# A change to a kernel

A Trainium2 kernel in Tile. Each change is traced through the code before it is run; then its result is given, and at the end why.

## The inputs

From the reference program:

~~~python
D_MODEL = 1024
BATCH = 1
SEQ = 512
DEPTH = 1
GRID_W = 64
CTX_LEN = 256
RET_HEADS = 4
RET_DK = 128
RET_DV = 128
RET_CHUNK = 128
GLA_HEADS = 4
GLA_DK = 64
GLA_DV = 128
GLA_RANK = 16
GLA_TAU = 16.0
GLA_CHUNK = 64
RET_WIDTH = RET_HEADS * RET_DV
GLA_WIDTH = GLA_HEADS * GLA_DV
D_MIX = RET_WIDTH + GLA_WIDTH
D_FF = 2816
N_MOD = 9
ROPE_BASE = 10000.0
EPS = 1e-6
IN_WIDTHS = (RET_HEADS * RET_DK, RET_HEADS * RET_DK, RET_WIDTH, RET_WIDTH,
             GLA_HEADS * GLA_DK, GLA_HEADS * GLA_DK, GLA_WIDTH, GLA_WIDTH, GLA_RANK, GLA_RANK)
IN_COLS = sum(IN_WIDTHS)
IN_SPLITS = tuple(int(v) for v in np.cumsum(IN_WIDTHS)[:-1])
N_ATTN_HEADS = 8
HEAD_DIM = 64
ATTN_WIDTH = N_ATTN_HEADS * HEAD_DIM
N_RG_BLOCKS = 8
RG_WIDTH = 512
RG_BLOCK = RG_WIDTH // N_RG_BLOCKS
MIX_WIDTH = ATTN_WIDTH + RG_WIDTH
IN_COLS_2 = 3 * ATTN_WIDTH + 2 * RG_WIDTH
DILATED_PATTERNS = ((128, 1), (512, 4), (2048, 16))
BAND_BLOCK = 64
ROPE_THETA = 10000.0
CONV_WIDTH = 4
RG_C = 8.0
def setup_inputs(seed=0):
    out = dict(first_inputs(seed))
    for name, value in second_inputs(seed + 1).items():
        if name != "x":
            out[name + "_2"] = value
    return out
def setup_inputs(seed=0):
    import zlib
    import numpy as np
    out = dict(_drawn_inputs(seed))
    spreads = {}
    factors = {'norm1_w': 5.843,
     'ret_norm_w': 6.61,
     'gla_norm_w': 6.976,
     'norm3_w': 6.271,
     'rg_a_b_2': 8.0,
     'rg_x_b_2': 8.0,
     'norm_cross_g_2': 8.0,
     'norm_mem_g_2': 6.988,
     'norm_mlp_g_2': 5.491}
    for name, (base, spread) in spreads.items():
        noise = np.random.default_rng([zlib.crc32(name.encode()), seed]).standard_normal(out[name].shape)
        drawn = base * np.exp(spread * noise) if base else spread * noise
        out[name] = jnp.asarray(drawn.astype(out[name].dtype))
    for name, factor in factors.items():
        out[name] = (out[name] * factor).astype(out[name].dtype)
    return out
~~~

## The kernel

This version passes the check below. Parts that the changes do not touch are left out, as marked.

~~~python
import math
from contextlib import ExitStack
import numpy as np
import concourse.bass as bass
import concourse.tile as tile
from concourse import mybir
from concourse.masks import make_identity
from concourse._compat import with_exitstack
F32 = mybir.dt.float32
F32R = mybir.dt.float32r
I32 = mybir.dt.int32
U8 = mybir.dt.uint8
AF = mybir.ActivationFunctionType
ALU = mybir.AluOpType
P = 128
D = 1024
NK = D // P
NL = 512
NC = 256
DFF = 2816
NF = DFF // P
DFF2 = 4096
EPS = 1e-6
FFN1_GROUPS = (6, 6, 5, 5)
FFN2_GROUPS = (8, 7, 7)
# ... lines 26 to 31 stand in the diff
FIRST = 7
MOST = {"as": 2, "at": 2, "gl": 2, "gs": 2, "gx": 2, "rs": 2, "cs": 2, "ctp": 2, "rgr": 2, "rgi": 2}
LEVELS = (1, 2, 4, 8, 16, 32)
VEC = {}
_n = 0
for _name, _w in (
    ("norm1_w", 8), ("norm2_w", 8), ("norm3_w", 8), ("final_norm_w", 8),
# ... lines 39 to 46 left out
class View:
# ... lines 48 to 53 left out
    def __getitem__(self, key):
        return self._with(lambda ap: ap[key], self._probe()[key])
# ... lines 56 to 65 left out
    def bitcast(self, dtype):
        return self._with(lambda ap: ap.bitcast(dtype), self._probe())
# ... lines 68 to 72 left out
class Planned(View):
    STRETCH = 256
    def __init__(self, make, key, dtype, shape):
        n = max(1, shape[1] // self.STRETCH) if len(shape) == 2 and key[0] != "pp" else 1
        super().__init__(self, (), tuple(shape), tuple(range(n)))
        self.make, self.key, self.dtype, self.got = make, key, dtype, None
        self.keys = (key,)
        self.writer, self.readers = [None] * n, [[] for _ in range(n)]
        self.first = self.last = None
        self.left = 0
    def __getitem__(self, key):
        v = super().__getitem__(key)
        if len(self.parts) > 1 and isinstance(key, tuple) and len(key) == 2 and isinstance(key[1], slice):
            at = range(self.shape[1])[key[1]]
# ... lines 87 to 93 left out
class Engine:
    def __init__(self, plan, name, engine):
        self._plan, self._name, self._engine = plan, name, engine
    def __getattr__(self, method):
        def call(*args, **kwargs):
            self._plan.add(self._name, self._engine, method, args, kwargs)
        return call
TABLES = {
    AF.Exp: (0, 6), AF.Tanh: (0, 2, 8, 10, 11, 18), AF.Sigmoid: (2,), AF.Silu: (18,), AF.Sin: (9, 18),
    AF.Sqrt: (3,), AF.Ln: (5, 6), AF.Gelu_apprx_tanh: (11,),
}
class Plan:
    HOP = 130
    HOPS = {("PE", "ACT"): 190, ("PE", "DVE"): 190, ("DVE", "PE"): 250, ("ACT", "PE"): 250}
    CHAIN = 130
# ... lines 109 to 116 stand in the diff
        self.caps[(pool.name, tag)] = bufs - spare
        t = Planned(lambda: pool.tile(shape, dtype, tag=tag, name=name, bufs=bufs), (pool.name, tag), dtype, shape)
        if most:
            t.keys += (("kind", kind),)
            self.caps[t.keys[1]] = most
        return t
    def add(self, name, engine, method, args, kwargs):
        outs = [args[0]] + ([kwargs["accum_out"]] if "accum_out" in kwargs else [])
        outs = [x for x in outs if isinstance(x, View)]
        ins = [x for x in list(args[1:]) + [v for k, v in kwargs.items() if k != "accum_out"] if isinstance(x, View)]
        i = len(self.ops)
        deps = set()
        for x in ins:
            deps.update(x.tile.writer[p] for p in x.parts)
        for x in outs:
            for p in x.parts:
                deps.add(x.tile.writer[p])
                deps.update(x.tile.readers[p])
        for x in ins:
            for p in x.parts:
                x.tile.readers[p].append(i)
# ... lines 138 to 140 left out
        deps.discard(None)
        deps.discard(i)
        tiles = {x.tile for x in ins + outs}
        for t in tiles:
            t.left += 1
            t.last = i
            if t.first is None:
                t.first = i
        func = None
# ... lines 150 to 156 stand in the diff
        if name == "PE":
            n = cols(args[0])
            rhs = args[2] if method == "matmul" else args[1]
            if method == "matmul" and rhs.tile.dtype == F32R and n >= 256:
                self.warm = True
                return 0.422 * n
            part = 1 if args[0].shape[0] != 64 else 0.75 if n == 64 else 0.53
# ... lines 164 to 170 stand in the diff
        if name == "ACT":
            return 93 + 0.833 * n + 93 * sum(isinstance(kwargs.get(k), View) for k in ("bias", "scale", "accum_out"))
        if name == "POOL":
            return 150 + 2.1 * n
        if method == "reciprocal":
            return 60 + 6.3 * n
        if method == "tensor_tensor_reduce":
            return 330 + 1.04 * n
        pointers = sum(isinstance(x, View) and x.shape == (128, 1) for x in args[1:])
        fast = method in ("tensor_copy", "tensor_scalar", "memset") and not any(x.tile.key[0] == "pp" for x in ins)
        return 66 + (0.53 if fast else 1.04) * n + 60 * pointers
    def issue(self):
        ops, n = self.ops, len(self.ops)
        waiting = [len(o[5]) for o in ops]
        after = [[] for _ in ops]
        for i, o in enumerate(ops):
            for d in o[5]:
                after[d].append(i)
        ready = [0.0] * n
        load = {}
        for key, cap in self.caps.items():
            load[key] = np.zeros(n + 1, np.int32)
        seen = set()
        for o in ops:
            for t in o[6]:
                if t not in seen:
                    seen.add(t)
                    for key in t.keys:
                        load[key][t.first : t.last + 1] += 1
        for key, v in load.items():
            assert v.max() <= self.caps[key], f"{key}: {v.max()} tiles at once for {self.caps[key]} places"
        free = {key: [0.0] * cap for key, cap in self.caps.items()}
        engines = sorted({o[0] for o in ops})
        avail = {e: [] for e in engines}
        for i in range(n):
            if waiting[i] == 0:
                avail[ops[i][0]].append(i)
# ... lines 208 to 214 left out
        def allowed(i):
            when = 0.0
            need = {}
            for t in ops[i][6]:
                if t not in ahead:
                    for key in t.keys:
                        k, first = need.get(key, (0, 0))
                        need[key] = k + 1, max(first, t.first)
            for key, (k, first) in need.items():
                if len(free[key]) < k:
                    return None
                if first > oldest and load[key][oldest:first].max() + k > self.caps[key]:
                    return None
                when = max(when, sorted(free[key])[k - 1])
            return when
        def pick(e):
            t0, choice = None, None
            cand = []
            for i in avail[e]:
                if i > oldest + self.WINDOW:
                    continue
                w = allowed(i)
                if w is not None:
                    cand.append((max(ready[i], w, clock[e]), i))
            if not cand:
                return None
            first = min(c[0] for c in cand)
# ... lines 242 to 247 stand in the diff
            if e == "ACT":
                stay = [c for c in now if ops[c[1]][8] is None or table in ops[c[1]][8]]
                old = min(now, key=lambda c: c[1])
                if stay and not (first - ready[old[1]] > self.PATIENCE):
                    now = stay
            c = min(now, key=lambda c: c[1])
            return c
        while oldest < n:
            for e in list(stale):
                best[e] = pick(e)
# ... lines 258 to 270 stand in the diff
            start[i] = t0
            stale.add(e)
            for t in tiles:
                begins = t not in ahead
                if begins:
                    for key in t.keys:
                        free[key].remove(min(free[key]))
                        if t.first > oldest:
                            load[key][oldest : t.first] += 1
                    ahead[t] = oldest
                left[t] -= 1
                if left[t] == 0:
                    for key in t.keys:
                        free[key].append(landed + self.HOP)
                        load[key][max(oldest, ahead[t]) : t.last + 1] -= 1
                    stale.update(engines)
                elif begins:
                    stale.update(engines)
            for j in after[i]:
                waiting[j] -= 1
                same = ops[j][0] == e
                hop = (0 if e in ("SP", "PE") else self.CHAIN) if same else self.HOPS.get((e, ops[j][0]), self.HOP)
                ready[j] = max(ready[j], landed + hop)
                if waiting[j] == 0:
                    avail[ops[j][0]].append(j)
                    stale.add(ops[j][0])
# ... lines 297 to 302 left out
        for i in order:
            name, engine, method, args, kwargs, _, tiles = ops[i][:7]
            begun = {t.key for t in tiles if t.got is None}
            args = [x.real() if isinstance(x, View) else x for x in args]
            kwargs = {k: x.real() if isinstance(x, View) else x for k, x in kwargs.items()}
            ins = getattr(engine, method)(*args, **kwargs).ins
            behind = {previous[key].name for key in (name, *begun) if key in previous}
# ... lines 310 to 316 left out
def tile_two_blocks(ctx: ExitStack, tc: tile.TileContext, a: dict, out: bass.AP, dbg=None):
    nc = tc.nc
    dbg = dbg or {}
    plan = Plan(tc)
    V, S_, G, T = (plan.engine(x, y) for x, y in (("DVE", nc.vector), ("ACT", nc.scalar), ("POOL", nc.gpsimd), ("PE", nc.tensor)))
    sync = plan.engine("SP", nc.sync)
    cp = ctx.enter_context(tc.tile_pool(name="cp", bufs=1))
    wp = ctx.enter_context(tc.tile_pool(name="wp", bufs=2))
    sp = ctx.enter_context(tc.tile_pool(name="sp", bufs=SLOTS))
    tp = ctx.enter_context(tc.tile_pool(name="tp", bufs=2))
    pp = ctx.enter_context(tc.tile_pool(name="pp", bufs=8, space=bass.MemoryType.PSUM))
    counter = [0]
    def fresh(base):
        counter[0] += 1
        return f"{base}_{counter[0]}"
    def slot(base="s"):
        return plan.tile(sp, [P, 512], F32, "s", fresh(base), SLOTS)
    def slotr(base="r"):
        return plan.tile(sp, [P, 512], F32R, "s", fresh(base), SLOTS)
# ... lines 336 to 339 left out
    def bank(base="p"):
        return plan.tile(pp, [P, 512], F32, "ps", fresh(base), 8, 0, base, MOST.get(base, 0))
    def wide4(base="w4"):
        return plan.tile(tp, [P, 1024], F32, "w4", fresh(base), 4)
    def small(cols, base="c", dt=F32):
        return plan.tile(cp, [P, cols], dt, fresh("t_" + base), fresh(base), 1)
# ... lines 346 to 348 left out
    ident = small(P, "ident")
    make_identity(nc, ident.handle())
    wide = small(P, "wide")
    V.memset(wide, 1.0)
    ones = wide[:, :1]
    vec = small(NVEC, "vec")
    sync.dma_start(vec, a["vecs"])
# ... lines 356 to 365 stand in the diff
        lo = plan.tile(wp, [P, 1024], F32R, "wl", fresh("wl"), WBUFS)
        split(hi[:, :cols], lo[:, :cols], raw[:, :cols], by)
        return hi, lo
    def split(dst_hi, dst_lo, src, by=V):
        S_.activation(dst_hi, src, AF.Copy)
        by.tensor_tensor(dst_lo, src, dst_hi.bitcast(F32), op=ALU.subtract)
    def product(dst, x, y, start=True, stop=True):
        T.matmul(dst, x[0], y[0], start=start, stop=False)
        T.matmul(dst, x[0], y[1], start=False, stop=False)
        T.matmul(dst, x[1], y[0], start=False, stop=stop)
    def gemm(outs, lhs, rhs):
        n = len(lhs)
        for k in range(n):
            for s, o in enumerate(outs):
                T.matmul(o, lhs[k][0], rhs[s][k][0], start=(k == 0), stop=False)
                T.matmul(o, lhs[k][0], rhs[s][k][1], start=False, stop=False)
        for k in range(n):
            for s, o in enumerate(outs):
                T.matmul(o, lhs[k][1], rhs[s][k][0], start=False, stop=(k == n - 1))
# ... lines 385 to 388 left out
    def wspare(ap, width=P):
        raw, parts = wraw(ap, 1024), []
        for i in range(2):
            two = slotr("sh"), slotr("sl")
            split(*two, raw[:, 512 * i : 512 * i + 512])
            parts += wcols(two, 512 // width, width)
        return parts
    def sumsq(parts, add=True, base="ss", by=V):
        n = parts[0][0].shape[-1]
        terms = []
        for i, (x, sc) in enumerate(parts):
            q = slot(base)[:, :n]
            S_.activation(q, x, AF.Square, scale=sc)
            if add and terms and i + 1 < len(parts):
                by.tensor_tensor(terms[0], terms[0], q, op=ALU.add)
            else:
                terms.append(q)
        return terms
    def colsum(terms, dst):
        n = terms[0].shape[-1] // P
        for t in range(n):
            for i, q in enumerate(terms):
                T.matmul(dst[:, t : t + 1], q[:, t * P : (t + 1) * P], ones, start=(i == 0), stop=(i == len(terms) - 1))
# ... lines 412 to 427 stand in the diff
            T.matmul(dst[:, t * P : (t + 1) * P], y[:, t : t + 1].to_broadcast([P, P]), ident, start=True, stop=True)
    def rstd(views, by=V):
        n = views[0].shape[-1]
# ... lines 431 to 436 stand in the diff
        spread(rstd(views, by), n // P, rb)
        return rb[:, :n]
    def factors(y, *scales):
        rb = bank("rb")
        spread(y, 4, rb)
        made = [slot("fac") for _ in scales]
        for t, sc in zip(made, scales):
            S_.activation(t, rb, AF.Copy, scale=sc)
        return made
    class Stream:
        def __init__(self, n, x):
            self.n, self.x, self.h = n, x, None
        def room(self):
            if self.n == 512:
                self.h = [(slotr("hh"), slotr("hl")) for _ in range(NK)]
            else:
                two = [slotr("h2") for _ in range(NK)]
                self.h = [(t[:, :NC], t[:, NC:]) for t in two]
# ... lines 455 to 458 left out
    def fill(st, a, b, rb, gain, shift):
        for k in range(NK):
            h = slot("h")[:, : b - a]
            V.scalar_tensor_tensor(h, st.x[k][:, a:b], gain(k), rb, op0=ALU.mult, op1=ALU.mult)
# ... lines 463 to 465 left out
    def renorm(gain, shift):
        def f(span):
# ... lines 468 to 470 left out
            fill(st, a, b, rms_rstd([x[:, a:b] for x in st.x]), gain(st), shift(st))
        return f
    def carry(gain):
        def f(o):
            if o == 0:
                lat.room()
            hi, lo = lat.h[o]
            S_.activation(hi, lat.x[o], AF.Copy, scale=gain(o))
            V.scalar_tensor_tensor(lo, lat.x[o], gain(o), hi.bitcast(F32), op0=ALU.mult, op1=ALU.subtract)
# ... lines 480 to 482 left out
    def gemm_span(lhs, span, pairs):
        st, a, b = span
        po = bank()[:, : b - a]
        gemm([po], lhs, [cutp(pairs, a, b)])
        return po
    def project(lhs, pairs_of, update, streams, after=None, each=None):
        whole = [(st, 0, st.n) for st in streams]
        for o in range(NK if after is None else NK - TAIL):
            ps = [bank()[:, : st.n] for st in streams]
# ... lines 492 to 503 left out
    def spans_of(streams):
        lat = streams[0]
        return [(lat, 0, 256), (lat, 256, 512), *((st, 0, st.n) for st in streams[1:])]
    def load(n, name, ap):
        per = 512 // n
        t = [slot(name) for _ in range(NK // per)]
        for k, x in enumerate(t):
            sync.dma_start(x, ap[:, per * k : per * k + per])
        return Stream(n, [t[k // per][:, (k % per) * n : (k % per + 1) * n] for k in range(NK)])
    mod = [[[small(1, "mod") for _ in range(NK)] for _ in range(2)] for c in range(2)]
    mod += [[small(NK, "mod") for _ in range(2 if c < 5 else 1)] for c in range(2, 9)]
# ... lines 515 to 527 stand in the diff
        t = small(8, "gain")
        V.tensor_scalar(t, mod[c][s], 1.0, None, op0=ALU.add)
        V.tensor_mul(t, t, col(name, 0, 8))
        return lambda k: t[:, k : k + 1]
    def shift_of(c, s):
        return lambda k: mod[c][s][:, k : k + 1]
    def half_gate(c, s):
        t = small(8, "gate")
        V.tensor_scalar(t, mod[c][s], 0.5, None, op0=ALU.mult)
        return lambda k: t[:, k : k + 1]
    dp = ctx.enter_context(tc.tile_pool(name="dp", bufs=1, space=bass.MemoryType.DRAM))
    md = plan.tile(dp, [P, 4, NL], F32, "md", "md", 1)
    def memory():
        mem.room()
        for k in range(NK):
            hi, lo = mem.h[k]
            gain = col("norm_mem_g_2", k)
            S_.activation(hi, mem.x[k], AF.Copy, scale=gain)
            V.scalar_tensor_tensor(lo, mem.x[k], gain, hi.bitcast(F32), op0=ALU.mult, op1=ALU.subtract)
        ck2 = [slot("ck") for _ in range(2)]
        for u in range(4):
# ... lines 549 to 555 stand in the diff
            V.tensor_mul(ck2[u // 2][:, (u % 2) * NC : (u % 2 + 1) * NC], po, memf[:, :NC])
            yield
        cv = [slot("cv") for _ in range(2)]
        for u in range(2):
            w = wspare(a["w_cv"][u][:, :1024], 256) + wspare(a["w_cv"][u][:, 1024:], 256)
            for m in range(2):
                po = bank()[:, :256]
                tok_major(w, mem.h, m, po)
                S_.activation(cv[m][:, u * 256 : (u + 1) * 256], po, AF.Copy, scale=y[:, m : m + 1])
# ... lines 565 to 573 stand in the diff
        for k in range(NK):
            gain, b = small(1, "gain"), mod[0][s][k]
            ada_first(1, s, k, junk)
            V.scalar_tensor_tensor(gain, mod[1][s][k], 1.0, col("norm1_w", k), op0=ALU.add, op1=ALU.mult)
            ada_first(0, s, k, junk)
            x = slot("xn")[:, : st.n]
            V.tensor_mul(x, st.x[k], rb)
            hi, lo = st.h[k]
            S_.activation(hi, x, AF.Identity, scale=gain, bias=b)
            S_.activation(x, x, AF.Identity, scale=gain, bias=b)
            V.tensor_sub(lo, x, hi.bitcast(F32))
            yield
    def conditions(s):
        t = wide4("cond")
# ... lines 588 to 601 stand in the diff
            T.matmul(sums[i], ups[i][k][0], lat.h[k][0], start=(k == 0), stop=False)
            T.matmul(sums[i], ups[i][k][0], lat.h[k][1], start=False, stop=False)
            T.matmul(sums[i], ups[i][k][1], lat.h[k][0], start=False, stop=(k == NK - 1))
    for k in range(NK):
        next(normal)
        for i in range(len(ups)):
            begin(i, k)
        for i in range(len(ups), min(FIRST, k + 2)):
# ... lines 610 to 619 stand in the diff
            if st not in made:
                made[st] = f(0 if st is lat else 1)
            return made[st]
        return get
    def log1p_exp_neg(x, cols):
        t = [small(cols, "l1p") for _ in range(6)]
        xa, n, r, e, z, s = t
        V.tensor_scalar(xa, x, -1.0, None, op0=ALU.mult)
        V.tensor_tensor(xa, xa, x, op=ALU.min)
        V.tensor_scalar(xa, xa, -87.0, None, op0=ALU.max)
        big = 12582912.0
        V.tensor_scalar(n, xa, 1.4426950408889634, big, op0=ALU.mult, op1=ALU.add)
# ... lines 632 to 638 left out
        V.tensor_scalar(n, n, 127.0, 8388608.0, op0=ALU.add, op1=ALU.mult)
        bits = small(cols, "bits", I32)
        V.tensor_copy(bits, n)
        V.tensor_mul(e, e, bits.bitcast(F32))
        V.tensor_scalar(z, e, 2.0, None, op0=ALU.add)
# ... lines 644 to 650 left out
        V.scalar_tensor_tensor(s, z, 2.0, s, op0=ALU.mult, op1=ALU.mult)
        return s
    def swiglu(streams, up, down, groups, gate, side=None, after=None, each=None, begun=(), ahead=0):
        f0, first = 0, ahead
        for g, F in enumerate(groups):
            hid = {st: [] for st in streams}
            def finish(span, t, hi, lo, p1, p3):
                _, x, y = span
# ... lines 659 to 661 left out
            def some(f, part):
                act = {st: slot("act") for st in part}
                for st in part:
                    if st.n == 512:
                        hid[st].append((slotr("hi"), slotr("lo")))
                    else:
                        t2 = slotr("hid")
                        hid[st].append((t2[:, :NC], t2[:, NC:]))
# ... lines 670 to 672 left out
                if g == 0 and f < LEAD and not first:
# ... lines 674 to 678 left out
                for j, w in enumerate(ws):
                    if not ps[j]:
                        ps[j] = [bank()[:, : st.n] for st in part]
# ... lines 682 to 685 left out
            for f in range(f0, f0 + F):
                some(f, streams[:1] if f < first else streams)
                if f == first - 1:
                    for e in range(first):
                        some(e, streams[1:])
                if side is not None:
                    side(f)
            def update(span, o, po):
                st, x, y = span
                V.scalar_tensor_tensor(st.x[o][:, x:y], po, gate(st)(o), st.x[o][:, x:y], op0=ALU.mult, op1=ALU.add)
# ... lines 696 to 709 stand in the diff
           renorm(per_stream(lambda s: gain_of("norm2_w", 4, s)), per_stream(lambda s: shift_of(3, s))), begun=sums, ahead=ALONE)
    for k in range(NK):
        dump(f"x1_{k}", lat.x[k])
        dump(f"c1_{k}", ctx_.x[k])
    hl_, hc_ = lat.h, ctx_.h
    xd = plan.tile(dp, [P, NK, NL], F32, "xd", "xd", 1)
    for k in range(NK):
        sync.dma_start(xd[:, k], xt[k])
    dec = small(8, "dec")
# ... lines 719 to 724 left out
    def fm(ap, with_ctx, evac):
        w = wcols(wload(ap))
        ps = [bank()] + ([bank()[:, :NC]] if with_ctx else [])
        if leading[0] > 0:
            leading[0] -= 1
            two = [ps[0], bank()]
            for i, span in enumerate(((0, 256), (256, 512))):
                gemm([two[i][:, :256]], w, [cutp(lat.h, *span)])
                evac(slice(*span), two[i][:, :256])
            if with_ctx:
                gemm([ps[1]], w, [ctx_.h])
                evac(None, ps[1])
            return
        gemm(ps, w, [lat.h] + ([ctx_.h] if with_ctx else []))
# ... lines 739 to 741 left out
    def keep(dst, scale=1.0, dst_c=None):
        def f(sl, po):
            if sl is None:
                S_.activation(dst_c, po, AF.Copy)
            else:
                S_.activation(dst[:, sl], po, AF.Copy, scale=scale)
        return f
    def times(dst, factor):
        return lambda sl, po: V.tensor_mul(dst[:, sl], po, factor[:, sl])
# ... lines 751 to 753 left out
    fm(a["w_rank"], True, keep(rank_l, 1.0, rank_c[:, :NC]))
# ... lines 755 to 758 left out
    onec = small(8, "onec")
    V.memset(onec, 1.0)
    lvl = plan.tile(sp, [P, 2048], U8, "s", "lvl", SLOTS)
    lvl = [lvl[:, i * NC : (i + 1) * NC] for i in range(len(LEVELS))]
# ... lines 763 to 767 left out
    gq = [slot("gq") for _ in range(2)]
    gk = [slot("gk") for _ in range(2)]
    gkc2 = slot("gkc")
    gkc = [gkc2[:, i * NC : (i + 1) * NC] for i in range(2)]
# ... lines 772 to 774 left out
    def log_gate(zdir, ft, h, n, c):
        base = 32 * zdir
        pz = bank("pz")[:, :n]
        T.matmul(pz, gw[base : base + 16, ft * P : (ft + 1) * P], h[base : base + 16, :n], start=True, stop=True)
        b = col("gla_gate_b_b" if zdir else "gla_gate_b_f", ft)
        e = slot("ge")[:, :n]
        S_.activation(e, pz, AF.Abs, bias=b)
        S_.activation(e, e, AF.Exp, scale=-1.0)
        S_.activation(e, e, AF.Ln, bias=1.0)
        g = slot("gg")[:, :n]
        V.tensor_scalar(g, pz, b, 0.0, op0=ALU.add, op1=ALU.min)
# ... lines 786 to 791 left out
    cum_l = [[log_gate(z, ft, rank_l, NL, slot("gc")) for z in range(2)] for ft in range(2)]
    cum_c = []
    for ft in range(2):
        c2 = slot("gcc")
        cum_c.append([log_gate(z, ft, rank_c, NC, c2[:, z * NC : (z + 1) * NC]) for z in range(2)])
    def value_units(ap, dst):
        for u in range(2):
            w = wwide(ap[u])
            for t in range(6):
                po = bank()[:, :256]
# ... lines 802 to 805 left out
                S_.activation(dst[t][:, u * 256 : (u + 1) * 256], po, AF.Copy)
    def value_pairs(ap):
        w, made = wwide(ap), []
        for t in range(6):
            po, two = bank()[:, :256], slotr("gv")
# ... lines 811 to 814 left out
            made.append((two[:, :256], two[:, 256:]))
            split(*made[-1], po)
        return made
    zmul = [None] * 8
    stat = plan.tile(cp, [P, 32], F32, "mstat", "mstat", 1)
    i16 = 1.0 / 16.0
    def head_out(h, o_ps, kind):
        sq = slot("osq")
        S_.activation(sq, o_ps, AF.Square)
        o = slot("o")
        S_.activation(o, o_ps, AF.Copy)
        zmul[h] = o
        return sq
    def head_stats(h, sq):
        st = bank("ost")
# ... lines 830 to 832 left out
    for ft in range(2):
# ... lines 834 to 837 left out
        fa = plan.tile(tp, [P, 6, 8], F32, "fa", fresh("fa"), 2)
        A128Q, A128K, A256Q, A256K, AXQF, AXQB = range(6)
        fc = plan.tile(tp, [P, 2, 4], F32, "fc", fresh("fc"), 2)
# ... lines 841 to 849 left out
        def scan(dst, src):
            n = src.shape[-1]
            V.tensor_tensor_scan(dst, onec[:, :n], src, 0.0, ALU.mult, ALU.add)
# ... lines 853 to 860 left out
        S_.activation(fa, fa, AF.Exp, scale=i16)
        S_.activation(fc, fc, AF.Exp, scale=i16)
        def c64(x):
            return x.rearrange("p (c t) -> p c t", t=64)
        def to_edge(cum, n, edge, e):
            V.tensor_sub(c64(e), c64(cum)[:, :, edge : edge + 1].to_broadcast([P, n // 64, 64]), c64(cum))
            S_.activation(e, e, AF.Exp, scale=i16)
            return e
        def decay(cum, n):
            e = slot("dc")[:, :n]
            S_.activation(e, cum, AF.Exp, scale=i16)
# ... lines 872 to 875 left out
        QF, QB = scaled(q, decay(bf, NL)), scaled(q, decay(bb, NL))
        KF, KB = scaled(k, to_edge(bf, NL, 63, slot("ed"))), scaled(k, to_edge(bb, NL, 0, slot("ed")))
        kx = slot("kx")
        KCF, KCB = scaled(kc, to_edge(cf, NC, 63, kx[:, :NC])), scaled(kc, to_edge(cb, NC, 0, kx[:, NC:]))
        def far(dst, src, f, c0, c1):
            V.tensor_tensor(c64(dst)[:, c0:c1], c64(src)[:, c0:c1],
# ... lines 882 to 897 left out
        over = wide4("over")
        low, high = slice(0, 64), slice(64, 128)
        for of, ob, o in ((XQF, XQB, over[:, :NL]), (KCF, KCB, over[:, NL : NL + NC])):
# ... lines 901 to 903 left out
        ctxk, ctxq = (KCF, over[:, NL : NL + NC]), (XQF, over[:, :NL])
        pg = [[slot("pg") for _ in range(4)] for _ in range(2)]
        q2 = slot("q2")
        S_.activation(q2, q, AF.Copy, scale=2.0)
        po = [bank("go") for _ in range(2)]
        def blocks(dst, x, y, r):
            for t in range(4):
                for s in range(2):
                    c = slice(t * P + 64 * s, t * P + 64 * s + 64)
                    T.matmul(dst[64 * s : 64 * s + 64, 64 * t : 64 * t + 64], x[r, c], y[r, c], start=True, stop=True)
# ... lines 914 to 939 left out
        for li, h in enumerate(LEVELS):
# ... lines 941 to 946 left out
            rb = b_[:, :, 1, 0:1].to_broadcast([P, nb, h])
# ... lines 948 to 960 left out
        for hh in range(2):
            h = 2 * ft + hh
            for t in range(4):
                for s in range(2):
                    rows, c = slice(64 * s, 64 * s + 64), slice(hh * NC + 64 * t, hh * NC + 64 * t + 64)
# ... lines 966 to 1007 left out
        V.tensor_reduce(mu, v3, axis=mybir.AxisListType.X, op=ALU.add)
        V.tensor_scalar(mu, mu, -1.0 / P, None, op0=ALU.mult)
        V.tensor_tensor(v3, v3, mu.unsqueeze(2).to_broadcast([P, 4, P]), op=ALU.add)
# ... lines 1011 to 1013 left out
    V.tensor_scalar(twice, ident, 1.0, None, op0=ALU.add)
# ... lines 1015 to 1055 left out
    for h in range(8):
        rb = bank("orb")
# ... lines 1058 to 1060 left out
    def projection(name, pairs, gate, after=None, each=None, nk=NK):
        def update(span, o, po):
            _, x, y = span
# ... lines 1064 to 1069 left out
    lat.x = xt = [slot("x") for _ in range(NK)]
# ... lines 1071 to 1103 left out
    V.tensor_scalar(ang, ang, invf, None, op0=ALU.mult)
# ... lines 1105 to 1122 left out
    V.tensor_scalar(psin, psin, sgn, None, op0=ALU.mult)
# ... lines 1124 to 1159 left out
    V.tensor_scalar(sp4, sp4, 4.0, None, op0=ALU.mult)
# ... lines 1161 to 1172 left out
    def attend(hp):
        pt = []
        for hh in range(2):
            r = slice(64 * hh, 64 * hh + 64)
            for i in range(4):
                ps = bank("as")
                q, (k, lo) = aq[hp][hh][:, i * P : (i + 1) * P], ak[hp]
                T.matmul(ps, q, k[hh], start=True, stop=False)
                T.matmul(ps, q[r], lo[r], start=False, stop=True)
                sm = slot("asm")
                mx = plan.tile(tp, [P, 1], F32, "mx", fresh("mx"), 4)
                dn = plan.tile(tp, [P, 1], F32, "dn", fresh("dn"), 4)
                V.tensor_tensor_reduce(sm, ps, lnc[i], -1.0, 3.0e38, ALU.add, ALU.min, accum_out=mx)
                S_.activation(sm, sm, AF.Exp, scale=-1.0, bias=mx, accum_out=dn)
                V.reciprocal(dn, dn)
                G.tensor_tensor(sm, sm, dn.to_broadcast([P, NL]), op=ALU.mult)
                pq = bank("at")
                for j in range(4):
                    T.transpose(pq[:, j * P : (j + 1) * P], sm[:, j * P : (j + 1) * P], ident)
                pt.append(slot("pt"))
                S_.activation(pt[-1], pq, AF.Copy)
        po = bank("ao")
        for i in range(4):
            for j in range(4):
                for hh in range(2):
                    h = 2 * hp + hh
                    T.matmul(po[64 * hh : 64 * hh + 64, i * P : (i + 1) * P], av[j][:, h * 64 : h * 64 + 64],
                             pt[4 * hh + i][:, j * P : (j + 1) * P], start=(j == 0), stop=(j == 3))
        o = slot("aov")
        S_.activation(o, po, AF.Copy)
# ... lines 1203 to 1205 left out
    def recur(*tiles):
        made = []
        for i in tiles:
            rgw = slot("rgw")
            sync.dma_start(rgw, a["rg_w"][:, i])
            for z in range(2):
                c = 4 * z + i
                pr, pi = bank("rgr"), bank("rgi")
                T.matmul(pr, rgw[:, (2 * z) * P : (2 * z + 1) * P], uc[i], start=True, stop=True)
                T.matmul(pi, rgw[:, (2 * z + 1) * P : (2 * z + 2) * P], uc[i], start=True, stop=True)
# ... lines 1216 to 1218 left out
                G.tensor_tensor(i_, i_, uc[i], op=ALU.mult)
                made.append((i, z, c, r_, i_, slot("rg_a")))
        for i, z, c, r_, i_, a_ in made:
            S_.activation(a_, r_, AF.Exp, scale=sp8[:, c : c + 1])
            S_.activation(r_, r_, AF.Tanh, scale=sp4[:, c : c + 1])
        for i, z, c, r_, i_, a_ in made:
# ... lines 1225 to 1265 left out
    ck2, cv = [slot("ck") for _ in range(2)], [slot("cv") for _ in range(2)]
    for i, t in enumerate(ck2 + cv):
        sync.dma_start(t, md[:, i])
    ck = [ck2[i // 2][:, (i % 2) * NC : (i % 2 + 1) * NC] for i in range(4)]
    cq = [slot("cq") for _ in range(4)]
    (crossf,) = factors(rstd(xt), 128.0 ** -0.5)
# ... lines 1272 to 1274 left out
    for h in range(4):
        pt = []
        for i in range(4):
            ps = bank("cs")[:, :NC]
            T.matmul(ps, cq[h][:, i * P : (i + 1) * P], ck[h], start=True, stop=True)
            mx = plan.tile(tp, [P, 1], F32, "mx", fresh("mx"), 4)
            dn = plan.tile(tp, [P, 1], F32, "dn", fresh("dn"), 4)
            V.tensor_reduce(mx, ps, axis=mybir.AxisListType.X, op=ALU.max)
            V.tensor_scalar(mx, mx, -1.0, None, op0=ALU.mult)
            sm = slot("csm")[:, :NC]
            S_.activation(sm, ps, AF.Exp, bias=mx, accum_out=dn)
            V.reciprocal(dn, dn)
            G.tensor_tensor(sm, sm, dn.to_broadcast([P, NC]), op=ALU.mult)
            pq = bank("ctp")
            for j in range(2):
                T.transpose(pq[:, j * P : (j + 1) * P], sm[:, j * P : (j + 1) * P], ident)
            pt.append(slot("cpt")[:, :NC])
            S_.activation(pt[-1], pq[:, :NC], AF.Copy)
        po = bank("co")
        for i in range(4):
            for j in range(2):
                T.matmul(po[:, i * P : (i + 1) * P], cv[j][:, h * P : (h + 1) * P], pt[i][:, j * P : (j + 1) * P],
                         start=(j == 0), stop=(j == 1))
        o = slot("cov")
        S_.activation(o, po, AF.Copy)
        mix.append(pair(o))
# ... lines 1301 to 1303 left out
    def last_norm(span):
        _, x, y = span
        rb = rms_rstd([t[:, x:y] for t in lat.x])
        for k in range(NK):
            o = slot("out")[:, : y - x]
            V.scalar_tensor_tensor(o, lat.x[k][:, x:y], col("norm_final_g_2", k), rb, op0=ALU.mult, op1=ALU.mult)
            sync.dma_start(out[:, k, x:y], o)
    (mlpf,) = factors(rstd(xt), 1.0)
    f0 = 0
    for g, F in enumerate(MLP_GROUPS):
        hid = []
        for f in range(f0, f0 + F):
            t, pr = slot("mact"), (slotr("hi"), slotr("lo"))
            def ev_m(sl, pl):
                V.scalar_tensor_tensor(t, pl, 0.0, mlpf, op0=ALU.max, op1=ALU.mult)
                S_.activation(t, t, AF.Square)
                split(*pr, t)
            fm(a["mlp_up"][f], False, ev_m)
            hid.append(pr)
        def update(span, o, po):
            _, x, y = span
            V.tensor_add(lat.x[o][:, x:y], po, lat.x[o][:, x:y])
        project(lambda o: wcols(wload(a[f"mlp_dn{g}"][o], F * P), F), lambda st: hid, update, [lat],
                last_norm if g == len(MLP_GROUPS) - 1 else None)
        f0 += F
    plan.issue()
def _units(w):
    k, m = w.shape
    t = w.reshape(k // P, P, m // P, P)
    return np.ascontiguousarray(t.transpose(2, 1, 0, 3)).reshape(m // P, P, k)
def _wide(w, width=256):
    k, m = w.shape
    t = w.reshape(k // P, P, m // width, width)
    return np.ascontiguousarray(t.transpose(2, 1, 0, 3)).reshape(m // width, P, (k // P) * width)
def _cols(v):
    return v.reshape(-1, P).T
def _fm(x):
    n, f = x.shape
    return np.ascontiguousarray(x.T.reshape(f // P, P, n).transpose(1, 0, 2))
def _constants():
    f32 = np.float32
    c = {}
    i = np.arange(NL)
    p = np.arange(P)
    freqs = (10000.0 ** (-np.arange(32, dtype=np.float64) / 32)).astype(f32)
    ang = np.zeros((P, NL), f32)
    row, colm = (i // 64).astype(f32), (i % 64).astype(f32)
    for b in range(2):
        src = row if b == 0 else colm
        for half in range(2):
            ang[64 * b + 32 * half : 64 * b + 32 * half + 32] = freqs[:, None] * src[None, :]
# ... lines 1355 to 1362 left out
    c["levels"] = np.stack([(x >= h) & (x < 2 * h) for h in LEVELS], axis=1).astype(f32).reshape(P, 64 * len(LEVELS))
    cm = np.ones((P, NL), f32)
    cm[:, ::64] = 0.0
    c["chunk_mask"] = cm
    d = np.abs(i[:, None] - i[None, :])
    cnt = (d <= 64).astype(np.int64) + ((d <= 256) & (d % 4 == 0)) + ((d <= 1024) & (d % 16 == 0))
    lc = np.where(cnt > 0, np.log(np.maximum(cnt, 1).astype(np.float64)), -1e30).astype(f32)
    c["log_count"] = np.ascontiguousarray(lc.reshape(4, P, NL).transpose(1, 0, 2))
    return c
def _arrange(inputs):
# ... lines 1373 to 1379 stand in the diff
        vecs[:, o : o + w] = v
    for name in ("norm1_w", "norm2_w", "norm3_w", "final_norm_w", "norm_mix_g_2", "norm_cross_g_2", "norm_mem_g_2",
                 "norm_mlp_g_2", "norm_final_g_2", "ada_b", "ret_norm_w", "gla_norm_w", "gla_gate_b_f",
                 "gla_gate_b_b", "conv_w_2", "conv_b_2", "rg_a_b_2", "rg_x_b_2", "rg_lambda_2"):
        put(name, _cols(g[name]))
    put("ret_decay", np.concatenate([g["ret_decay_f"][0], g["ret_decay_b"][0]])[None, :])
    r["cond"] = np.ascontiguousarray(np.broadcast_to(np.concatenate([g["c"][0], g["c_ctx"]])[None, :], (P, 2 * D)))
    r["vecs"] = vecs
    r["positions"] = np.ascontiguousarray(np.broadcast_to(g["positions_2"].reshape(1, NL), (P, NL)))
    w = g["ada_w"][0].reshape(D, 9, D)
    r["ada_w"] = np.ascontiguousarray(w.transpose(1, 2, 0)).reshape(9, NK, P, D)
    def ffn(pre, w1, w3, w2, groups):
        if w3 is not None:
            r[pre + "_up"] = np.ascontiguousarray(
                np.stack([_units(w1), _units(w3)], axis=1)).reshape(2 * NF, P, D)
# ... lines 1395 to 1408 left out
    rank = np.zeros((D, P), f32)
# ... lines 1410 to 1429 left out
    r["rg_w"] = rg.reshape(P, 4, 512)
    return r
def kernel(**inputs):
    import concourse.bacc as _bacc
    import concourse.tile as _tile
    from concourse import mybir as _mybir
    from concourse.bass_utils import run_bass_kernel_spmd as _run
# ... lines 1437 to 1443 left out
    out = nc.dram_tensor("out_0_dram", (P, NK, NL), _mybir.dt.float32, kind="ExternalOutput").ap()
# ... lines 1445 to 1448 left out
    return np.ascontiguousarray(got.transpose(2, 1, 0)).reshape(1, NL, D)
~~~

## The check

Each version is built for the chip and then run in the instruction-level simulator with its race detector on. The run must end, and the outputs must be finite and agree with the reference within bounds. A version can fail by a data race, a semaphore race, a deadlock, NaN or inf, wrong values, a read of memory that it has not written, or a refusal by the build. The simulator fills memory that was never written with NaN and refuses most reads of bytes that still belong to an earlier tile. Tile gives a tile its slot at its first write; tiles of one tag take their slots in the order in which the code first writes them, while other ready work may be reordered; a deadlock over slots is found when the kernel is built.

## Change 1, to the kernel above

~~~diff
--- before.py
+++ after.py
@@ -26,6 +26,8 @@
 MLP_GROUPS = (8, 8, 8, 8)
 SLOTS = 60
 WBUFS = 5
+RAWS = 4
+ARAWS = 2
 TAIL = 3
 LEAD = 2
 ALONE = 6
@@ -109,8 +111,18 @@
     SWITCH = 1300
     PATIENCE = 6000
     YIELD = 0.3
+    RUSH = 200
+    LANDING = 2000
     def __init__(self, tc):
-        self.tc, self.ops, self.caps, self.warm = tc, [], {}, False
+        self.tc, self.ops, self.caps, self.warm, self.urgent = tc, [], {}, False, False
+    def hurry(self):
+        plan = self
+        class Hurry:
+            def __enter__(self):
+                plan.urgent = True
+            def __exit__(self, *_):
+                plan.urgent = False
+        return Hurry()
     def engine(self, name, engine):
         return Engine(self, name, engine)
     def tile(self, pool, shape, dtype, tag, name, bufs, spare=0, kind=None, most=0):
@@ -150,7 +162,7 @@
         if name == "ACT":
             func = TABLES.get(kwargs.get("func", args[2] if len(args) > 2 else None))
         cost = self.cost(name, method, args, kwargs, outs, ins)
-        self.ops.append((name, engine, method, args, kwargs, deps, tiles, cost, func))
+        self.ops.append((name, engine, method, args, kwargs, deps, tiles, cost, func, self.urgent))
     def cost(self, name, method, args, kwargs, outs, ins):
         def cols(x):
             return int(np.prod(x.shape[1:]))
@@ -164,7 +176,7 @@
             if method == "transpose":
                 part = 0.5
             return part * max(1.69 * n * (1 if self.warm else 2), 213.0 if n < 64 else 107.0)
-        if name == "SP":
+        if method == "dma_start":
             x = outs[0] if outs else ins[0]
             return int(np.prod(x.shape)) * 4 / 360.0 + 50
         n = max(cols(x) for x in outs)
@@ -242,6 +254,9 @@
             if e in ("DVE", "ACT"):
                 i = min(c[1] for c in cand if c[0] <= first + 1.0)
                 soon = [c for c in cand if c[1] < i and c[0] - first <= self.YIELD * ops[i][7]]
+                rush = [c for c in cand if ops[c[1]][9] and c[0] - first <= self.RUSH]
+                if rush:
+                    return min(rush)
                 if soon:
                     first = min(soon, key=lambda c: c[1])[0]
             now = [c for c in cand if c[0] <= first + 1.0]
@@ -258,13 +273,13 @@
             stale.clear()
             e, c = min(((e, c) for e, c in best.items() if c is not None), key=lambda x: (x[1][0], x[1][1]))
             t0, i = c
-            name, engine, method, args, kwargs, deps, tiles, cost, func = ops[i]
+            name, engine, method, args, kwargs, deps, tiles, cost, func, _ = ops[i]
             if func is not None and table not in func:
                 table = func[0]
                 t0 += self.SWITCH
             end = t0 + cost
             clock[e] = end
-            landed = end + (2000 if e == "SP" else 0)
+            landed = end + (self.LANDING if method == "dma_start" else 0)
             avail[e].remove(i)
             done[i] = True
             order.append(i)
@@ -356,10 +371,12 @@
     def col(name, i=0, n=1):
         o, w = VEC[name]
         return vec[:, o + i : o + i + n]
-    def wraw(ap, cols):
-        raw = plan.tile(wp, [P, 1024], F32, "wr", fresh("wr"), 6)
-        sync.dma_start(raw[:, :cols], ap)
+    def wraw(ap, cols, queue=sync, tag="wr", n=RAWS):
+        raw = plan.tile(wp, [P, 1024], F32, tag, fresh(tag), n)
+        queue.dma_start(raw[:, :cols], ap)
         return raw
+    def araw(c, j):
+        return wraw(a["ada_w"][c, j], 1024, G, "wa", ARAWS)
     def wload(ap, cols=1024, by=V):
         raw = wraw(ap, cols)
         hi = plan.tile(wp, [P, 1024], F32R, "wh", fresh("wh"), WBUFS)
@@ -412,16 +429,18 @@
     def rsqrt(m, cols):
         y = plan.tile(tp, [P, 32], F32, "rs_y", fresh("rsy"), 2)[:, :cols]
         t = plan.tile(tp, [P, 32], F32, "rs_t", fresh("rst"), 2)[:, :cols]
-        V.tensor_scalar(y.bitcast(I32), m.bitcast(I32), 1, None, op0=ALU.logical_shift_right)
-        V.tensor_scalar(y.bitcast(I32), y.bitcast(I32), -1, 0x5F3759DF, op0=ALU.mult, op1=ALU.add)
-        for _ in range(3):
-            V.tensor_mul(t, y, y)
-            V.scalar_tensor_tensor(t, t, -0.5, m, op0=ALU.mult, op1=ALU.mult)
-            V.scalar_tensor_tensor(y, t, 1.5, y, op0=ALU.add, op1=ALU.mult)
+        with plan.hurry():
+            V.tensor_scalar(y.bitcast(I32), m.bitcast(I32), 1, None, op0=ALU.logical_shift_right)
+            V.tensor_scalar(y.bitcast(I32), y.bitcast(I32), -1, 0x5F3759DF, op0=ALU.mult, op1=ALU.add)
+            for _ in range(3):
+                V.tensor_mul(t, y, y)
+                V.scalar_tensor_tensor(t, t, -0.5, m, op0=ALU.mult, op1=ALU.mult)
+                V.scalar_tensor_tensor(y, t, 1.5, y, op0=ALU.add, op1=ALU.mult)
         return y
     def mean_eps(src, cols, scale):
         m = plan.tile(tp, [P, 32], F32, "rs_m", fresh("rsm"), 2)[:, :cols]
-        V.tensor_scalar(m, src, scale, EPS, op0=ALU.mult, op1=ALU.add)
+        with plan.hurry():
+            V.tensor_scalar(m, src, scale, EPS, op0=ALU.mult, op1=ALU.add)
         return m
     def spread(y, n, dst):
         for t in range(n):
@@ -431,6 +450,11 @@
         st = bank("st")
         colsum(sumsq([(x, 1.0) for x in views], by=by), st)
         return rsqrt(mean_eps(st[:, : n // P], n // P, 1.0 / D), n // P)
+    def rstd_rows(ap, n):
+        ss, junk = small(n // P, "ss"), wide4("junk")
+        for t in range(n // P):
+            S_.activation(junk, wraw(ap[t], 1024), AF.Square, accum_out=ss[:, t : t + 1])
+        return rsqrt(mean_eps(ss, n // P, 1.0 / D), n // P)
     def rms_rstd(views, by=V):
         n = views[0].shape[-1]
         rb = bank("rb")
@@ -515,13 +539,13 @@
     def ada(c, sets):
         junk = wide4("junk")
         for j in range(NK):
-            w = wraw(a["ada_w"][c, j], 1024)
+            w = araw(c, j)
             for s in sets:
                 V.tensor_tensor_reduce(junk, w, cond[s], 1.0, col("ada_b", NK * c + j), ALU.mult, ALU.add,
                                        accum_out=mod[c][s][:, j : j + 1])
             yield
     def ada_first(c, s, k, junk):
-        w = wraw(a["ada_w"][c, k], 1024)
+        w = araw(c, k)
         V.tensor_tensor_reduce(junk, w, cond[s], 1.0, col("ada_b", NK * c + k), ALU.mult, ALU.add,
                                accum_out=mod[c][s][k])
     def gain_of(name, c, s):
@@ -549,7 +573,7 @@
             po = bank()[:, :NC]
             gemm([po], wspare(a["w_ck"][u]), [mem.h])
             if u == 0:
-                y = rstd(mem.x)
+                y = rstd_rows(a["mem"], NC)
                 rb, memf = bank("rb"), slot("fac")
                 spread(y, 2, rb)
                 S_.activation(memf[:, :NC], rb[:, :NC], AF.Copy)
@@ -565,9 +589,12 @@
             yield
         for i, t in enumerate(ck2 + cv):
             sync.dma_start(md[:, i], t)
-    def first_norm(st):
-        rb = slot("rbs")[:, : st.n]
-        S_.activation(rb, rms_rstd(st.x), AF.Copy)
+    def first_factor(n, rows):
+        rb, made = bank("rb"), slot("rbs")[:, :n]
+        spread(rstd_rows(rows, n), n // P, rb)
+        S_.activation(made, rb[:, :n], AF.Copy)
+        return made
+    def first_norm(st, rb):
         s = 0 if st is lat else 1
         junk = wide4("junk")
         st.room()
@@ -588,14 +615,11 @@
         sync.dma_start(t, a["cond"][:, 1024 * s : 1024 * s + 1024])
         S_.activation(t, t, AF.Silu)
         return t
-    cond = [conditions(0), None]
+    latf = first_factor(NL, a["x"])
     lat = load(NL, "x", a["xT"])
     xt = lat.x
-    mem = load(NC, "mem", a["memT"])
-    early = memory()
-    for _ in range(2):
-        next(early)
-    normal = first_norm(lat)
+    cond = [conditions(0), None]
+    normal = first_norm(lat, latf)
     sums, ups = [], []
     def begin(i, *ks):
         for k in ks:
@@ -610,10 +634,9 @@
             ups.append(wcols(wload(a["ffn1_up"][i])) if i < WBUFS else wspare(a["ffn1_up"][i]))
             sums.append(bank())
             begin(i, *range(k + 1))
-    for _ in early:
-        pass
-    ctx_ = load(NC, "ctx", a["ctxT"])
-    cond[1] = conditions(1)
+    mem = load(NC, "mem", a["memT"])
+    early = memory()
+    ctx_ = Stream(NC, None)
     def per_stream(f):
         made = {}
         def get(st):
@@ -696,14 +719,22 @@
             project(lambda o: wcols(wload(down[g][o], F * P), F), lambda st: hid[st], update, streams,
                     after if g == len(groups) - 1 else None, each if g == len(groups) - 1 else None)
             f0 += F
-    normal = first_norm(ctx_)
+    def second_norm():
+        ctx_.x = load(NC, "ctx", a["ctxT"]).x
+        factor = first_factor(NC, a["ctx"])
+        cond[1] = conditions(1)
+        yield from first_norm(ctx_, factor)
+    normal = second_norm()
     rest = (step for c in range(2, 9) for step in ada(c, (0, 1) if c < 5 else (0,)))
     def ffn1_side(f):
-        if f < 4:
+        if f < 2:
+            for _ in range(3 + f):
+                next(early, None)
+        elif f < ALONE:
             for _ in range(2):
                 next(normal, None)
         else:
-            for _ in range(4 if f < 6 else 3):
+            for _ in range(4):
                 next(rest, None)
     swiglu([lat, ctx_], a["ffn1_up"], [a[f"ffn1_dn{g}"] for g in range(len(FFN1_GROUPS))], FFN1_GROUPS,
            per_stream(lambda s: half_gate(2, s)), ffn1_side,
@@ -1373,7 +1404,8 @@
     f32 = np.float32
     g = {k: np.asarray(v) for k, v in inputs.items()}
     r = _constants()
-    r["xT"], r["ctxT"], r["memT"] = _fm(g["x"][0]), _fm(g["ctx"][0]), _fm(g["mem_2"][0])
+    for name, key in (("x", "x"), ("ctx", "ctx"), ("mem", "mem_2")):
+        r[name], r[name + "T"] = g[key][0].reshape(-1, P, D), _fm(g[key][0])
     vecs = np.zeros((P, NVEC), f32)
     def put(name, v):
         o, w = VEC[name]
~~~

### Trace

**Step 1. The hunks in order.**
- Constants: `RAWS = 4`, `ARAWS = 2`.
- `Plan`: an `urgent` flag, `hurry()`, `RUSH` and `LANDING`. A tenth field goes into each op.
- `cost` and `landed` now key on `method == "dma_start"`.
- `pick` may return a rushed op on DVE or ACT.
- `wraw` takes a queue, tag and count. Tag "wr" drops from 6 to 4, and tag "wa" has 2, issued from `G`.
- `rsqrt` and `mean_eps` are wrapped in `hurry`.
- New `rstd_rows` uses a small "ss" tile, a "w4" junk tile and "wr" tiles of row-major input.
- `ada` and `ada_first` use `araw`.
- `memory` takes `y` from `rstd_rows(a["mem"], NC)`.
- `first_norm` takes its factor as an argument, made by `first_factor`.
- The start is reordered: `mem`, `early` and `ctx_` move, and `ctx_ = Stream(NC, None)`.
- `second_norm` is a new generator. `ffn1_side` has a new schedule.
- `_arrange` adds row-major `x`, `ctx` and `mem`.

**Step 2. Space.** Tag "wr" held 6 × 4096 = 24576 bytes per partition. Now 4 × 4096 + 2 × 4096 = 24576 bytes. The additions are three "ss" tiles of 4, 2 and 2 columns, which is small growth.

**Step 3. Ops tuple.** The append has ten fields, and the unpack `tiles, cost, func, _ = ops[i]` takes ten. `pick` reads index 9, which is `urgent`, and index 8 is still `func`. The final loop reads `ops[i][:7]`. Does `return min(rush)` return a (time, index) pair? The candidates are such pairs, so it does. A rushed op comes from `avail[e]`, so its dependencies are already issued.

**Step 4. DMA from `G`.** `G` is the gpsimd engine, and the copy is float32 to float32 from DRAM to SBUF. The Trainium skill's DMA page allows plain DMAs on the software path. `add` takes `args[0]` as the output, so the reader in `tensor_tensor_reduce` gets a dependency on it. Nothing is wrong here.

**Step 5. `rstd_rows`.** For `n = 512`, `t` runs 0..3, and `wraw(ap[t], 1024)` brings [128, 1024]: token 128t + p on partition p. Square with `accum_out=ss[:, t : t + 1]` sums a token's 1024 features. `mean_eps(ss, 4, 1/D)` then gives one value per token, token-in-block on the partition and block on the column. `colsum` produced that same layout in `dst[:, t : t + 1]`. For `mem` and `ctx`, n = 256 and there are two columns. All columns of `ss` are written before `mean_eps` reads them. `r["x"]` is reshaped to (4, 128, 1024), which matches. The binding of `r` names to `a` is in left-out lines of `kernel`.

**Step 6. "w4" places (4).** At the start there is the lat junk tile, then `cond[0]`, then the `first_norm` junk. In `memory` there are `cond[0]` and one junk. In `second_norm` there are `cond[0]`, its junk, then `cond[1]` and the `first_norm` junk. The peak is 3, under 4.

**Step 7. `memory` under the new schedule.** Its yields are four in the `ck` loop and two in the `cv` loop, and a seventh `next` runs the `md` stores. `ffn1_side(0)` gives 3 and `ffn1_side(1)` gives 4, total 7. The stores are therefore traced, and `md` is written before the later `sync.dma_start(t, md[:, i])`. `y` is read by the `cv` copies as `scale=y[:, m : m + 1]`. No other `rsqrt` is traced between, as `second_norm` starts only at f = 2, so the two "rs_y" places hold.

**Step 8. Banks.** `FIRST = 7` sums are held in the opening loop. `first_norm` no longer takes a bank there. At `ffn1_side(0)`, the sums of the first pair look consumed, leaving about 5, and `memory` needs `po` and `rb`, giving 7 of 8. The exact use of `begun` is in left-out lines. No overflow is shown.

**Step 9. Is `ctx_` ready when it is first read?** `ctx_.x` and `ctx_.h` begin as `None`. The first `next(normal)` of `second_norm` loads x, makes the factor and `cond[1]`, and enters `first_norm`. That calls `st.room()`, which makes eight "h2" tiles, and does k = 0 up to the yield. Each later `next` handles one more k. All eight pairs of `ctx_.h` therefore need eight `next` calls.

`swiglu` is called with `ahead=ALONE`, so `first = 6`. The first group is 6, so f runs 0..5 with this body:
`some(f, streams[:1] if f < first else streams)`
`if f == first - 1:` / `for e in range(first):` / `some(e, streams[1:])`
`if side is not None:` / `side(f)`

Run by hand:
- f = 0: lat only, then side(0) makes 3 early steps.
- f = 1: lat only, then side(1) makes 4 early steps.
- f = 2: side(2) makes two steps, k = 0, 1.
- f = 3: side(3), k = 2, 3.
- f = 4: side(4), k = 4, 5.
- f = 5: lat, then `5 == first - 1`, so `some(0..5, [ctx_])` is traced. Only after that does side(5) do k = 6, 7.

The old schedule did two steps at each of f = 0, 1, 2, 3, so eight steps were finished two trips before f = 5. The new one has six finished when the context units are traced.

**Step 10. Does anything else write `ctx_.h[6]` and `ctx_.h[7]` first?** `room()` only creates tiles and writes nothing. The writes are `S_.activation(hi, ...)` and `V.tensor_sub(lo, ...)` in `first_norm`, for k = 6 and 7, reached only in side(5). The opening loop `for k in range(NK): next(normal)` drives the lat generator, because `normal = second_norm()` is bound afterwards. The exact product lines of `some` (682 to 685) are left out. However, it makes `bank()[:, : st.n]` per stream for a contraction over D = 1024, and that needs all eight k.

**Step 11. Can the planner repair the order?** `add` forms dependencies from `x.tile.writer[p]`. For `h[6]` this is `None` when the matmul is added, and `deps.discard(None)` drops it. The later activation on `h[6]` instead depends on those readers, so the write is forced behind the read. Every schedule reads both halves of the two tiles before any write to them. The tile's first access is then a matmul read, with no first write to give it a slot.

**Step 12. Remaining place.** At f ≥ 6 `rest` gives 4 steps per trip. The total needed is 7 × 8 = 56, and the 16 trips f = 6..21 give 64, so all modulation columns are traced. `mod[2]` is written in the first two of these trips, before `half_gate(2, s)` is first needed in `project` of group 0 only if that comes later. Group 0 is exactly f = 0..5, so its `project` is traced after side(5), with no `rest` step run yet. `per_stream` evaluates `half_gate` at that call, reading `mod[2][s]` unwritten. The old schedule gave 4 steps at f = 4 and 4 at f = 5, which are the 8 steps of `ada(2)`. This is a second fault of the same kind.

**Step 13. Weighing.** Both faults are fixed by trace order and hold on every schedule. The first met is the context product reading `ctx_.h[6]` and `ctx_.h[7]` before any write, followed by the gate read of `mod[2]`. The expected end is a report of a read of memory never written, either by the build's tile tracking or by the simulator. NaN on the way is the less likely label.

Verdict before the run: it reads memory that it has not written, or goes out of bounds (chance of passing: 3 in 100).

### Result

The version read memory that it had not written, or went out of bounds.

~~~text
RuntimeError: Attempt to read data for sbuf tensor mod_72_84 (id: 11) accessed memory that's uninitialized
~~~

## Trying a fix

Step 12 found it: by the printed fresh() calls, which give each small() tile two numbers, mod_72 is mod[2][0], read by half_gate. The repair must finish ada(2) by side(5) and, for Step 9's fault, all eight ctx_ steps by side(4). ffn1_side sets both.

~~~diff
--- before.py
+++ after.py
@@ -731,9 +731,9 @@
             for _ in range(3 + f):
                 next(early, None)
-        elif f < ALONE:
-            for _ in range(2):
+        elif f < ALONE - 1:
+            for _ in range(3):
                 next(normal, None)
         else:
-            for _ in range(4):
+            for _ in range(8 if f < ALONE else 4):
                 next(rest, None)
     swiglu([lat, ctx_], a["ffn1_up"], [a[f"ffn1_dn{g}"] for g in range(len(FFN1_GROUPS))], FFN1_GROUPS,
~~~

Three trips of three steps cover the eight ctx_ tiles before the context products, and eight rest steps at f = 5 complete mod[2] before project. The later trips offer 64 steps for the 48 left. One "wa" tile is live at a time, "w4" stays within 4, and the earlier context writes fall where fewer hid slots are held. What remains is risk in left-out lines, or a fault hidden so far, such as in the row-major factors. Chance of passing: 86 in 100.

The patched version passed the check.

The pass confirms the two schedule edits together. Each was not run alone, so the run does not prove that the context edit was needed. Both cure by moving writers ahead of readers in the trace, and no check is touched. The price is two steps per trip becoming three, and eight `rest` steps put into f = 5. Naming the tile assumed no `fresh` call in left-out lines. The patched version was not run on a chip.

## Why change 1 failed

The deciding rule is that a reader needs its writer traced before it. It comes from `add`, where `deps.discard(None)` drops a missing writer and a write traced later is ordered behind its readers. Before the change, four `rest` steps at each of f = 4 and f = 5 completed `ada(2)`. By the code a chip would be harmed too: the gate would be half of stale bytes (not run).

The trace in hindsight. Step 12 decided it. Step 13 is false in "The first met is the context product": the message names a `mod` tile. The gate read has no dependency on a writer, so it was likely issued earlier; the value of `WINDOW` is left out.

The context fault of steps 9 to 11 follows from the printed order if the left-out products in `some` read all eight pairs, but the message does not show it. The patched version has neither fault: nine `normal` calls come before f = 5, of which the ninth only ends the generator, and eight `rest` steps come before `project`.

Steps 8 and 10 rested on left-out lines in `swiglu`, and step 5 on the left-out binding in `kernel`. The passing run settles, for the patched version, the doubts on banks and inputs.

To carry over. When a change moves steps of generators between the trips of a loop, count for each generator how many steps are traced before the first reader of each result. A planner that derives dependencies from trace order turns a late writer into a read of unwritten memory.
